# A change to a kernel

A Trainium2 kernel in raw Bass. Each change is traced through the code before it is run; then its result is given, and at the end why.

## The inputs

From the reference program:

~~~python
D_MODEL = 1024
BATCH = 1
SEQ = 512
DEPTH = 1
DEC_BATCH = 1
DEC_SEQ = 64
PAST_LEN = 512
CHUNK = 64
SB_HEAD_DIM = 64
SB_HEADS = D_MODEL // 128
SB_WIDTH = SB_HEADS * SB_HEAD_DIM
SB_QBLOCK = 128
LRU_WIDTH = D_MODEL // 2
LRU_BLOCKS = 8
LRU_BLOCK_DIM = LRU_WIDTH // LRU_BLOCKS
LRU_C = 8.0
CONV_W = 4
SSM_INNER = D_MODEL // 2
SSM_HEAD_DIM = 64
SSM_HEADS = SSM_INNER // SSM_HEAD_DIM
SSM_GROUPS = 2
SSM_HPG = SSM_HEADS // SSM_GROUPS
SSM_STATE = 128
SSM_CONV_DIM = SSM_INNER + 2 * SSM_GROUPS * SSM_STATE
MIX_WIDTH = SB_WIDTH + LRU_WIDTH + SSM_INNER
N_BRANCH = 3
IN_SPLITS = (SB_WIDTH, 2 * SB_WIDTH, 3 * SB_WIDTH,
             3 * SB_WIDTH + LRU_WIDTH, 3 * SB_WIDTH + 2 * LRU_WIDTH,
             3 * SB_WIDTH + 2 * LRU_WIDTH + SSM_INNER,
             3 * SB_WIDTH + 2 * LRU_WIDTH + SSM_INNER + SSM_CONV_DIM)
IN_PROJ_WIDTH = IN_SPLITS[-1] + SSM_HEADS
N_EXPERT_GROUPS = 4
EXPERTS_PER_GROUP = 8
N_EXPERTS = N_EXPERT_GROUPS * EXPERTS_PER_GROUP
~~~

The reference program's inputs, by name, type and shape:

~~~text
x_prompt: float32 [1, 512, 1024]
x_sample: float32 [1, 64, 1024]
cache_sb_k: float32 [1, 1, 512, 8, 64]
cache_sb_v: float32 [1, 1, 512, 8, 64]
state_lru_conv: float32 [1, 1, 3, 512]
state_lru_h: float32 [1, 1, 512]
state_ssm_conv: float32 [1, 1, 3, 1024]
state_ssm_h: float32 [1, 1, 8, 64, 128]
g_mix: float32 [1, 1024]
w_in: float32 [1, 1024, 4104]
w_gate: float32 [1, 1024, 3072]
b_gate: float32 [1, 3072]
w_branch_out: float32 [1, 1536, 1024]
w_out: float32 [1, 1024, 1024]
lru_conv_w: float32 [1, 4, 512]
lru_conv_b: float32 [1, 512]
lru_w_a: float32 [1, 8, 64, 64]
lru_b_a: float32 [1, 512]
lru_w_x: float32 [1, 8, 64, 64]
lru_b_x: float32 [1, 512]
lru_lambda: float32 [1, 512]
ssm_conv_w: float32 [1, 4, 1024]
ssm_conv_b: float32 [1, 1024]
ssm_dt_bias: float32 [1, 8]
ssm_a_log: float32 [1, 8]
ssm_d: float32 [1, 8]
ssm_norm_g: float32 [1, 512]
g_ffn: float32 [1, 1024]
w_router_group: float32 [1, 1024, 4]
b_router_group: float32 [1, 4]
w_router_expert: float32 [1, 1024, 32]
b_router_expert: float32 [1, 32]
w_expert_gate: float32 [1, 32, 1024, 512]
w_expert_up: float32 [1, 32, 1024, 512]
w_expert_down: float32 [1, 32, 512, 1024]
g_final: float32 [1024]
~~~

## The kernel

This version passes the check below. Parts that the changes do not touch are left out, as marked.

~~~python
from contextlib import ExitStack
import concourse.bass as bass
from concourse import mybir
F32 = mybir.dt.float32
F32R = mybir.dt.float32r
I32 = mybir.dt.int32
U32 = mybir.dt.uint32
ALU = mybir.AluOpType
ACT = mybir.ActivationFunctionType
AXX = mybir.AxisListType.X
P = 128
D = 1024
SEQ = 512
DEC = 64
PAST = 512
T = SEQ + DEC
HALF = T // 2
KD = D // P
TT = [(t * P, P) for t in range(SEQ // P)] + [(SEQ, DEC)]
NT = len(TT)
# ... lines 21 to 23 left out
KB = SEQ // P
W = 512
# ... lines 26 to 33 left out
SAMP = SEQ + GAP
# ... lines 35 to 40 left out
NG = 4
EPG = 8
NE = NG * EPG
DE = D // 2
BLK = 64
NA = T * 2
OVB = NA // (BLK + 1) + 1
OVB += OVB % 2
EPAIRS = NE // 2
OPAIRS = OVB // 2
NPC = EPAIRS + OPAIRS
# ... lines 52 to 64 left out
ROUND = 12582912.0
# ... lines 66 to 79 left out
NSLOT = 4
ITEMS = [("v", c, t, 0, 0) for ts in ((0, 1), (2,), (3,), (4,)) for c in range(2) for t in ts]
# ... lines 82 to 101 left out
OUT0 = len(ITEMS)
for _t in range(NT):
    ITEMS += [("o", _t, q, UIX[("out", 256 * q)], 0) for q in range(4)]
DVE_KINDS = ("k", "b", "o")
# ... lines 106 to 116 left out
SLOT, BEFORE, ARRIVAL = {0: 0, 1: FIRST_SLOT, 2: FIRST_SLOT + 1}, {0: None, 1: None, 2: None}, {0: 1, 1: 1, 2: 1}
# ... lines 118 to 125 left out
        _s = min((0, 2), key=lambda s: max(_free[s], _free[s + 1]))
    elif _u in (26, 28, OUTU + 1, OUTU + 3):
        _s = SLOT[_u - 1] + 1
    else:
        _s = min(range(NSLOT), key=lambda s: _free[s])
# ... lines 131 to 145 left out
    _e = 1 if _it[0] in DVE_KINDS else 0
# ... lines 147 to 154 left out
def job(item, *what):
    JOBS.setdefault(item, []).append((what[0], what[1:]))
for _u in SPLITS:
    job(SPLIT_AT[_u], "split", _u)
for _t in range(2, NT):
# ... lines 160 to 169 left out
for _s in range(MIX1 - MIX0):
# ... lines 171 to 190 left out
for _t in range(NT):
# ... lines 192 to 197 left out
    _s = MIX1 + SSD0 + 8 * _c
# ... lines 199 to 203 left out
for _i, _s in enumerate((26, 28)):
    job(MIX1 + _s, "mix_split", 1, _i)
for _t, _s in enumerate((34, 40, 48, 56, 63)):
    job(MIX1 + _s, "mix_split", 2, _t)
for _c in range(KD):
    for _h in range(2):
        job(min(IDX[("b", _c, _h, 2)] + 2, OUT0), "merged_split", _c, _h)
# ... lines 211 to 223 stand in the diff
    del JOBS[_i]
def trunk_and_experts(nc, a, o):
    ctx = ExitStack()
    with ctx:
# ... lines 228 to 236 left out
        def take(n):
            cut[0] += n
            assert cut[0] <= ARENA, cut[0]
            return cut[0] - n
        def at(off, *dims):
            n = 1
            for d in dims:
                n *= d
            v = arena[:, off:off + n]
            if len(dims) == 2:
                v = v.rearrange("p (a b) -> p a b", a=dims[0])
            if len(dims) == 3:
                v = v.rearrange("p (a b c) -> p a b c", a=dims[0], b=dims[1])
            return v
        def region(name, off, n, dt=F32R):
            return nc.alloc_sbuf_tensor_at(name, [P, n], dt, offset=arena_at + 4 * off)[:, :]
        ident, u_incl, u_strict, neg_l, neg_ones, ones, att_mask, ssd_mask = (
            at(take(P), P) for _ in range(8))
        cpar = at(take(NPAR), NPAR)
        cst = at(take(NST), NST)
        rowc = at(take(60), 60)
# ... lines 258 to 264 left out
        merged_off = take(KD * T)
# ... lines 266 to 280 left out
        early = region("early", early_off, NSLOT * 2048, F32)
# ... lines 282 to 315 left out
        first = region("first", cut[0], 2 * 2048, F32)
# ... lines 317 to 364 left out
        wexp_off = front
# ... lines 366 to 368 left out
        u2_off = take(2 * D)
        u2 = [at(u2_off + D * i, D) for i in range(2)]
# ... lines 371 to 377 stand in the diff
        iota_pf = at(u2T_off + D + OVB * NE + P, P)
        g_ffn_off = take(D)
        g_ffn = at(g_ffn_off, D)
        lg = at(take(NT * 36), NT, 36)
        v_top = [at(take(NT), NT) for _ in range(2)]
        masked_off = take(2 * NT * NE)
        e_masked = at(masked_off, NT, NE)
        e_cand = at(masked_off + NT * NE, NT, NE)
        picked = at(masked_off, 2, NT, NE)
        hot_off = take(2 * NT * NE)
        e_hot = [at(hot_off + NT * NE * s, NT, NE) for s in range(2)]
        both_hot = at(hot_off, 2, NT, NE)
# ... lines 390 to 400 stand in the diff
        tok_no = at(take(NT * P), NT * P).bitcast(I32)
        cut[0] = merged_off
# ... lines 403 to 410 left out
        y_high = region("y_high", y_off, D)
        y_rest = region("y_rest", g_ffn_off, D)
# ... lines 413 to 420 stand in the diff
            for d in dims:
                n *= d
            cs[0] += n
            assert cs[0] <= small + SMALL
            return at(cs[0] - n, *dims)
# ... lines 426 to 439 left out
        ss2 = tiny(8)
        rs2 = tiny(8)
# ... lines 442 to 448 stand in the diff
        iota_f = tiny(NE)
        tok_id = tiny(NT).bitcast(I32)
        iota_i = tiny(NE).bitcast(I32)
        tok_f = tiny(NT)
        tab = tiny(NPC).bitcast(I32)
        slot_tok = tiny(NPC)
        slot_weight = tiny(NPC)
        weight_now = tiny(1)
        idx_now = tiny(1).bitcast(I32)
        over_total = tiny(1).bitcast(I32)
        over_expert = tiny(OVB).bitcast(I32)
# ... lines 460 to 462 left out
        zb = ps("zb", [P, 2, 512])
        zz = [za, zb]
        oa = ps("oa", [P, 512])
        ms = ps("ms", [P, 512])
# ... lines 467 to 469 left out
        names = """
            route_ps route_in routed mix_high mix_rest vp_in consts gmix_in ut_u ut_h high_r rest_r wdt_r
            gb_zero par_in bc_in kp_in par_up ssq_r var_r std_r xn_r pe_par xt_ps ut_r pj_full pj_act pj_dve
            kp_ps kp_r ko_ps ko_r dt_ps dt_raw dt_r z_r nab_r ln_e l_r sp_r zw_r s_sum w_r_ o_r o_out
# ... lines 474 to 480 stand in the diff
        x_in = [sem(f"x_in{t}") for t in range(NT)]
        wg_in = [sem(f"wg_in{s}") for s in range(2)]
        ko_out = [sem(f"ko_out{s}") for s in range(2)]
        u2_out = [sem(f"u2_out{s}") for s in range(2)]
# ... lines 485 to 510 left out
        def _(sp):
# ... lines 512 to 553 left out
            def load(kind, i, first, second, turn=0):
# ... lines 555 to 558 left out
                if i is not None:
                    sp.wait_ge(S[used], i - before + 1)
                k = (DE if kind == "down" else D) // P
                for j, w in enumerate((first, second)):
                    half = dst[:, k * j:k * (j + 1), :].rearrange("p k f -> p (k f)").unsqueeze(1)
                    sp.dma_start(half, expert_w(name, w)).then_inc(arrived, 16)
            def expert_w(name, e):
                return a[name][0].rearrange("e (p k) f -> p e (k f)", p=P)[:, bass.ds(e, 1), :]
            sp.wait_ge(S["gm_r"], 4 * KD)
            sp.wait_ge(S["so_out"], 32)
# ... lines 569 to 576 stand in the diff
            load("gate", None, 1, 1 + EPAIRS, 1)
            with sp.Fori(0, EPAIRS // 2 - 1) as ii:
                for turn in range(2):
# ... lines 580 to 582 left out
                    load("down", i + 1, i + 1, i + 1 + EPAIRS)
# ... lines 584 to 590 stand in the diff
                    more.enter_context(sp.If(total > j))
# ... lines 592 to 596 left out
            for t, (o0, n) in enumerate(TT):
                sp.wait_ge(S["fin_r"], t + 1)
                dst = o["y_p"][0, o0:o0 + n, :] if t < NT - 1 else o["y_s"][0]
                sp.dma_start(dst, h[0:n, t, :]).then_inc(S["fin_out"], 16)
            sp.wait_ge(S["fin_out"], 16 * NT)
# ... lines 602 to 607 left out
        def _(pe):
# ... lines 609 to 889 left out
            def ffn_turn(t):
                o0, n = TT[t]
                z = zz[t % 2]
                pe.wait_ge(S["u2_r"], t + 1)
                if t >= 2:
                    pe.wait_ge(S["u2t_r"], t - 1)
                for k in range(KD):
# ... lines 897 to 902 stand in the diff
                pe.wait_ge(S["u2t_r"], t + 1)
                for k in range(KD):
                    m = pe.matmul(ms[0:n, t * 36:(t + 1) * 36], u2T[t % 2][:, k, 0:n], w_r[:, k, :],
                                  start=k == 0, stop=k == KD - 1)
                m.then_inc(S["lg_ps"], 1)
# ... lines 908 to 925 left out
            def scatter_over(j):
                for k in range(2 * NT):
# ... lines 928 to 932 left out
                    if k < 2:
                        pe.wait_ge(S["sc_r"], 2 * NT * (EPAIRS - 1))
# ... lines 935 to 941 left out
            def expert_pair(i, turn, before=True, over=None, first=False):
                mix = before and over is None
                pe.wait_ge(S["xg_in"], (i + 1) * 16)
# ... lines 945 to 951 stand in the diff
                                     xg.rearrange("s (p k) -> s k p", k=KD)[:, k, :], ident)
# ... lines 953 to 980 left out
                for q, done in enumerate(("down_a", "down_b")):
                    if before:
                        pe.wait_ge(S["yl_r"], 2 * i + q - 1)
                    for k in range(DE // P):
                        for j in range(2):
                            m = pe.matmul(zb[j * BLK:(j + 1) * BLK, q, :], hidT[:, k, j * BLK:(j + 1) * BLK],
# ... lines 987 to 1012 stand in the diff
            for n in range(NITEM + 1):
                for name, args in JOBS.get(n, []):
                    if name in steps:
# ... lines 1016 to 1033 stand in the diff
        @block.scalar
        def _(act):
            act.dma_start(st_a[0:KD, :], a["g_mix"][0].rearrange("(r p) -> r p", p=P)).then_inc(S["gmix_in"], 16)
            def x_norm(t):
# ... lines 1038 to 1267 left out
            def ffn_turn(t):
                o0, n = TT[t]
                act.wait_ge(S["u2_r"], t + 1)
                act.dma_start(u2d[o0:o0 + n, :], u2[t % 2][0:n, :]).then_inc(u2_out[t % 2], 16)
                act.wait_ge(S["u2t_ps"], t + 1)
                if t >= 2:
                    act.wait_ge(S["lg_ps"], t - 1)
                act.activation(u2T[t % 2][:, :, 0:n], zz[t % 2][:, :, :].rearrange("p a (b l) -> p (a b) l", l=P)
                               [:, :, 0:n], ACT.Copy).then_inc(S["u2t_r"], 1)
            def routing():
                act.wait_ge(S["fexp_in"], 1)
                act.activation(for_exp, for_exp, ACT.Exp).then_inc(S["fexp_r"], 1)
# ... lines 1280 to 1335 left out
            expert_pair(0, (0, 0), before=False)
            expert_pair(1, (1, 0))
# ... lines 1338 to 1344 stand in the diff
                    more.enter_context(act.If(total > j))
# ... lines 1346 to 1352 left out
        def bc(v, *shape):
            return v.to_broadcast(list(shape))
        @block.vector
        def _(dve):
            links = [0]
            def link(ins):
                links[0] += 1
                ins.then_inc(S["dve_c"], 1)
                dve.wait_ge(S["dve_c"], links[0])
# ... lines 1362 to 1625 left out
            def ssd_turn(c):
# ... lines 1627 to 1629 left out
                dve.tensor_tensor(out_mix[2][:, :, o0:o0 + n], oa[:, :].rearrange("p (j l) -> p j l", j=WT)[:, :, 0:n],
                                  bc(cpar[:, g:g + 4].unsqueeze(2), P, WT, n), ALU.mult).then_inc(S["oc_r"], 1)
            def ffn_norm(t):
# ... lines 1633 to 1638 left out
                if t == 0:
# ... lines 1640 to 1652 stand in the diff
                return bc(v.unsqueeze(1), P, k, v.shape[-1])
            def one_hot(ts, dst, values, top, cand, key, keys):
                nt, k = ts.stop - ts.start, values.shape[-1]
                dst, values, cand = (v[:, ts] for v in (dst, values, cand))
                top, key = top[:, ts], key[:, ts]
                def wide(v):
                    return bc(v.unsqueeze(2), P, nt, k)
                link(dve.tensor_reduce(top, values, AXX, ALU.max))
                link(dve.tensor_tensor(cand, values, wide(top), ALU.is_equal))
# ... lines 1662 to 1781 stand in the diff
                    n = TT[t][1]
# ... lines 1783 to 1787 left out
            def add_over(j):
                for k in range(2 * NT):
# ... lines 1790 to 1792 left out
                    if j == 0:
                        dve.wait_ge(S["sc_r"], 2 * NT * (EPAIRS - 2) + k + 1)
# ... lines 1795 to 1797 left out
            def expert_pair(i, turn, before=True, over=None, first=False):
                mix = before and over is None
                behind = not first
# ... lines 1801 to 1806 stand in the diff
                dve.scalar_tensor_tensor(out=gate_t, in0=gate_t, scalar=1.0, in1=za[:, 0, :],
# ... lines 1808 to 1837 left out
            def final_norm(t):
# ... lines 1839 to 1841 left out
                dve.wait_ge(S["gains_in"], 32)
                link(dve.reciprocal(rs3[0:n, t:t + 1], rs3[0:n, t:t + 1]))
# ... lines 1844 to 1852 stand in the diff
            x_turn(1)
# ... lines 1854 to 1858 left out
            for n in range(NITEM + 1):
                for name, args in JOBS.get(n, []):
                    if name in steps:
# ... lines 1862 to 1878 stand in the diff
            for t in range(NT):
# ... lines 1880 to 1885 left out
        def _(pool):
# ... lines 1887 to 2041 left out
                    pool.tensor_tensor(v, v, gtmp[k % 2], ALU.add).then_inc(S["gm_r"], 1)
            def ffn_norm(t):
                n = TT[t][1]
                if t == 0:
                    pool.wait_ge(S["gm_r"], 4 * KD)
                    pool.wait_ge(S["so_out"], 32)
                    pool.dma_start(g_ffn, a["g_ffn"][0:1, :].partition_broadcast(P)).then_inc(S["gains_in"], 16)
            steps = {f.__name__: f for f in (att_after, lru, ssd_decay, ssd_exp, ssd_mix, ffn_norm)}
            for n in range(NITEM + 1):
                if n == MIX1:
                    lru_weights()
                for name, args in JOBS.get(n, []):
                    if name in steps:
# ... lines 2055 to 2065 stand in the diff
            def expert_pair(i, turn, before=True):
# ... lines 2067 to 2087 stand in the diff
        ("lru_conv_p", (1, 1, GAP, W)), ("lru_h_p", (1, 1, W)), ("ssm_conv_p", (1, 1, GAP, XBC)),
        ("ssm_h_p", (1, 1, HEADS, HD, STATE)),
# ... lines 2090 to 2106 left out
~~~

## The check

Each version is built for the chip and then run in the instruction-level simulator with its race detector on. The run must end, and the outputs must be finite and agree with the reference within bounds. A version can fail by a data race, a semaphore race, a deadlock, NaN or inf, wrong values, a read of memory that it has not written, or a refusal by the build. The simulator fills memory that was never written with NaN and refuses most reads of bytes that still belong to an earlier tile.

## Change 1, to the kernel above

~~~diff
--- before.py
+++ after.py
@@ -211,13 +211,29 @@
 job(MIX1 + SSD0 + 4, "tails_turn", 0)
 job(MIX1 + SSD0 + 8 * 3 + 7, "state_out", 0)
 job(MIX1 + SSD0 + 8 * 4 + 7, "state_out", 1)
-for _t in range(NT):
-    job(OUT0 + 4 * (_t + 1), "ffn_norm", _t)
-    job(OUT0 + 4 * (_t + 1) + 2, "ffn_turn", _t)
-NEARLY = 3
+for _t in range(NT - 1):
+    _s = OUT0 + 4 * (_t + 1)
+    job(_s, "ffn_norm", _t)
+    job(_s + 2, "ffn_turn", _t)
+    _l = 3 if _t < NT - 2 else 2
+    job(_s + _l, "logits", _t)
+    if _t < NT - 2:
+        job(_s + 4, "pick_group", _t)
+        job(_s + 5, "pick_first", _t)
+        job(_s + 6, "pick_second", _t)
+        job(_s + 7, "ranks", _t)
+        job(_s + 7, "place_tile", _t)
+    else:
+        job(_s + 2, "pick_group", _t)
+        job(_s + 3, "pick_first", _t)
+_e = OUT0 + 4 * NT
+for _w in (("pick_second", NT - 2), ("ranks", NT - 2), ("ffn_norm", NT - 1), ("place_tile", NT - 2), ("hots", 0, NT - 1),
+           ("ffn_turn", NT - 1), ("logits", NT - 1), ("table", 0, NT - 1), ("pick_group", NT - 1),
+           ("pick_first", NT - 1), ("pick_second", NT - 1), ("ranks", NT - 1), ("place_tile", NT - 1),
+           ("hots", NT - 1, NT), ("table", NT - 1, NT), ("slots", 0), ("weights", 0)):
+    job(_e, *_w)
 NBANK = 4
 NMIX = 2 + NT
-job(OUT0 + 4 * NEARLY + 5, "early", 0)
 NITEM = len(ITEMS)
 for _i, _j in [(k, v) for k, v in JOBS.items() if k > NITEM]:
     JOBS.setdefault(NITEM, []).extend(_j)
@@ -371,7 +387,8 @@
         u2T_off = take(2 * D)
         u2T = [at(u2T_off + D * i, KD, P) for i in range(2)]
         place_hot = at(merged_off + D, 2 * NT, P)
-        col_hot = at(merged_off + D + 2 * NT * P, 2 * NT, NPC)
+        col_hot = at(merged_off + D + 2 * NT * P, 2 * NT, EPAIRS)
+        col_weight = at(merged_off + D + 2 * NT * (P + EPAIRS), 2 * NT, EPAIRS)
         g_fin = at(u2T_off, D)
         over_cmp = at(u2T_off + D, OVB, NE)
         iota_p = at(u2T_off + D + OVB * NE, P).bitcast(I32)
@@ -390,11 +407,13 @@
         hot_sum = at(take(NT * NE), NT, NE)
         g_cand = at(take(NT * NG), NT, NG)
         g_hot = at(take(NT * NG), NT, NG)
-        g_max, g_key, e_key, p_sel = (at(take(NT), NT) for _ in range(4))
+        g_max, g_key, p_sel = (at(take(NT), NT) for _ in range(3))
+        e_key = at(take(2 * NT), NT, 2)
         for_exp = at(take(NT * NG + NT), NT * NG + NT)
         tile_base = at(take((NT + 1) * NE), NT + 1, NE)
         n_over, over_incl, over_start = (at(take(NE), NE) for _ in range(3))
-        rank, first, expert, blk_no, place, col, side, is_over, div = (at(take(2 * NT), 2, NT) for _ in range(9))
+        rank, first, twice, place, col, side, is_over, div = (at(take(2 * NT), NT, 2) for _ in range(8))
+        even = at(take(EPAIRS), EPAIRS)
         eid = at(take(OVB), OVB)
         take(-cut[0] % 8)
         slot_hot = region("slot_hot", take(NT * P), NT * P)
@@ -413,8 +432,9 @@
         over_high = region("over_high", u2_off, D)
         over_rest = region("over_rest", u2_off + D, D)
         over_hot = region("over_hot", u2T_off + D, NT * P)
+        over_place = at(merged_off + D, 2 * NT, P)
+        over_col, over_weight = (at(merged_off + D + 2 * NT * (P + OPAIRS * i), 2 * NT, OPAIRS) for i in range(2))
         square = [at(wexp_off + 16384 + 512 * i, 512) for i in range(2 * NT)]
-        col_weight = at(merged_off + D + 2 * NT * P + 2 * NT * NPC, 2 * NT, NPC)
         cs = [small]
         def tiny(*dims):
             n = 1
@@ -442,7 +462,7 @@
         w_r = tiny(KD, 36)
         w_dt_hr = region("w_dt_high_r", small, KD * 8).rearrange("p (k n) -> p k n", k=KD)
         w_dt_rr = region("w_dt_rest_r", w_dt_off, KD * 8).rearrange("p (k n) -> p k n", k=KD)
-        w_sel = tiny(2, NT)
+        w_sel = tiny(NT, 2)
         ss3 = tiny(2, NT)
         rs3 = tiny(8)
         rev = tiny(NE)
@@ -474,7 +494,7 @@
             masked conv_c silu_t silu_r turn_ps turn_r lruw_in lruw_z lru_ps lru_tr lru_ac lru_gt lru_m2
             lru_mu lru_h ob_r hs_ps hs_r td_r dec_ps acs_r d_r ea_r em_r e_r m_r xdt_r xdd_r tz_r mix_ps
             hcd_r h_r y0_r y1_r y2_r yg_r ssy_r vy_r sy_r yn_r yt_ps oc_r so_ps so_r so_out v_out tl_out
-            tl_ps tl_r gm_r gains_in u2_r u2t_ps u2t_r lg_ps lg_r ids_r fexp_in fexp_r idx_r idx_seen xg_in
+            tl_ps tl_r gm_r gains_in u2_r u2t_ps u2t_r lg_ps lg_r ids_r fexp_in fexp_r idx_r idx_seen over_c xg_in
             xt2_ps xt2_a xt2_d wu_in wd_in gate_done up_done gate_th gate_mul hid_r hidt_ps hidt_r down_a
             down_b yh_r yl_r hot_r sc_ps sc_r over_ps over_r fin_r fin_out dve_c pool_c sp_dve sp_act lru_pool side_dma""".split()
         S = {n: sem(n) for n in names}
@@ -569,8 +589,6 @@
             sp.wait_ge(S["tl_out"], 16 * 6)
             load("gate", None, 0, EPAIRS)
             sp.wait_ge(S["pj_full"], NITEM)
-            for s in range(2):
-                sp.wait_ge(u2_out[s], 16 * ((NT + 1 - s) // 2))
             load("up", None, 0, EPAIRS)
             load("down", None, 0, EPAIRS)
             sp.wait_ge(S["xg_in"], 16)
@@ -584,7 +602,7 @@
             last = EPAIRS - 1
             load("up", last, last, last + EPAIRS)
             load("down", last, last, last + EPAIRS)
-            sp.wait_ge(S["routed"], 2)
+            sp.wait_ge(S["routed"], 3)
             total = sp.value_load(over_total[0:1, 0:1], min_val=0, max_val=OVB)
             with ExitStack() as more:
                 for j in range(OPAIRS):
@@ -897,6 +915,8 @@
                     m = pe.transpose(z[:, k // 4, (k % 4) * P:(k % 4) * P + n], u2[t % 2][0:n, k * P:(k + 1) * P],
                                      ident[0:n, 0:n])
                 m.then_inc(S["u2t_ps"], 1)
+            def logits(t):
+                o0, n = TT[t]
                 if t == 0:
                     pe.wait_ge(S["side_dma"], 32)
                     pe.wait_ge(S["so_r"], 2)
@@ -945,7 +965,7 @@
                 if before:
                     pe.wait_ge(S["hidt_r"], i)
                 else:
-                    pe.wait_ge(S["routed"], 3)
+                    pe.wait_ge(S["routed"], 2)
                 for k in range(KD):
                     z = oa if k < KD // 2 else ms
                     m = pe.transpose(z[:, (k % 4) * P:(k % 4 + 1) * P],
@@ -987,26 +1007,37 @@
                                           w_d[:, j * (DE // P) + k, q * 512:(q + 1) * 512],
                                           start=k == 0, stop=k == DE // P - 1)
                     m.then_inc(S[done], 1)
-            def ranks():
-                pe.wait_ge(S["route_in"], 1)
-                pe.matmul(ms[:, 0:NT * NE], u_strict, hot_sum, start=True, stop=False)
-                pe.matmul(ms[:, 0:NT * NE], ones, tile_base[:, 0:NT, :], start=False, stop=True)
-                pe.matmul(ms[:, NT * NE:(NT + 1) * NE], ones, tile_base[:, NT, :], start=True, stop=True
-                          ).then_inc(S["route_ps"], 1)
-            def table():
-                pe.wait_ge(S["route_in"], 2)
+            def ranks(t):
+                pe.wait_ge(S["route_in"], t + 1 if t < NT - 1 else NT + 1)
+                cols = slice(t * NE, (t + 1) * NE)
+                pe.matmul(oa[:, cols], u_strict, hot_sum[:, t, :], start=True, stop=False)
+                m = pe.matmul(oa[:, cols], ones, tile_base[:, t, :], start=False, stop=True)
+                if t == NT - 1:
+                    m = pe.matmul(oa[:, NT * NE:(NT + 1) * NE], ones, tile_base[:, NT, :], start=True, stop=True)
+                m.then_inc(S["route_ps"], 1)
+            def table(lo, hi):
+                pe.wait_ge(S["route_in"], NT if hi < NT else NT + 2)
+                for c in range(2 * lo, 2 * hi):
+                    m = pe.matmul(zb[:, 0, 0:EPAIRS], place_hot[:, c, :], col_hot[:, c, :], start=c == 0,
+                                  stop=c == 2 * NT - 1)
+                if hi == NT:
+                    m.then_inc(S["route_ps"], 1)
+            def weights(_):
+                pe.wait_ge(S["route_in"], NT + 3)
                 for c in range(2 * NT):
-                    m = pe.matmul(ms[:, 0:NPC], place_hot[:, c, :], col_hot[:, c, :], start=c == 0,
+                    m = pe.matmul(zb[:, 1, 0:EPAIRS], place_hot[:, c, :], col_weight[:, c, :], start=c == 0,
                                   stop=c == 2 * NT - 1)
                 m.then_inc(S["route_ps"], 1)
-                pe.wait_ge(S["route_in"], 3)
-                for c in range(2 * NT):
-                    m = pe.matmul(ms[:, P:P + NPC], place_hot[:, c, :], col_weight[:, c, :], start=c == 0,
-                                  stop=c == 2 * NT - 1)
+            def over_tables():
+                pe.wait_ge(S["route_in"], NT + 4)
+                for q, cols in enumerate((over_col, over_weight)):
+                    for c in range(2 * NT):
+                        m = pe.matmul(zb[:, q, 0:OPAIRS], over_place[:, c, :], cols[:, c, :], start=c == 0,
+                                      stop=c == 2 * NT - 1)
                 m.then_inc(S["route_ps"], 1)
             steps = {f.__name__: f for f in (past_keys, keys_out, dt_turn, att_scores, att_after, att_values,
                                              state_in, ssm_turn, lru, ssd_decay, ssd_mix, ssd_turn, tails_turn,
-                                             state_out, ffn_turn, params, x_turn)}
+                                             state_out, ffn_turn, logits, ranks, table, weights, params, x_turn)}
             x_turn(0)
             gain_turn()
             x_turn(1)
@@ -1016,18 +1047,18 @@
                         steps[name](*args)
                 if n < NITEM:
                     item(n)
-            ranks()
-            table()
             expert_pair(0, (0, 0), before=False)
             expert_pair(1, (1, 0), first=True)
             with pe.Fori(1, EPAIRS // 2) as ii:
                 expert_pair(2 * ii, (0, ii))
                 expert_pair(2 * ii + 1, (1, ii))
-            pe.wait_ge(S["routed"], 2)
+            pe.wait_ge(S["routed"], 3)
             total = pe.value_load(over_total[0:1, 0:1], min_val=0, max_val=OVB)
             with ExitStack() as more:
                 for j in range(OPAIRS):
                     more.enter_context(pe.If(total > j))
+                    if j == 0:
+                        over_tables()
                     expert_pair(EPAIRS + j, ((EPAIRS + j) % 2, (EPAIRS + j) // 2), over=j)
                     scatter_over(j)
             scatter(EPAIRS - 1, range(2 * NT))
@@ -1338,7 +1369,7 @@
             with act.Fori(1, EPAIRS // 2) as ii:
                 expert_pair(2 * ii, (0, ii))
                 expert_pair(2 * ii + 1, (1, ii))
-            act.wait_ge(S["routed"], 2)
+            act.wait_ge(S["routed"], 3)
             total = act.value_load(over_total[0:1, 0:1], min_val=0, max_val=OVB)
             with ExitStack() as more:
                 for j in range(OPAIRS):
@@ -1640,13 +1671,6 @@
                     dve.wait_ge(S["gains_in"], 16)
                 dve.scalar_tensor_tensor(out=u2[t % 2][0:n, :], in0=h[0:n, t, :], scalar=rs2[0:n, t:t + 1],
                                          in1=g_ffn[0:n, :], op0=ALU.mult, op1=ALU.mult).then_inc(S["u2_r"], 1)
-            def ffn_turn(t):
-                n = TT[t][1]
-                if t == 0:
-                    link(dve.memset(lg, 0.0))
-                dve.wait_ge(S["lg_ps"], t + 1)
-                dve.tensor_tensor(lg[0:n, t, :], ms[0:n, t * 36:(t + 1) * 36], rowc[0:n, 24:60], ALU.add
-                                  ).then_inc(S["lg_r"], 1)
             def per(v, k):
                 return bc(v.unsqueeze(2), P, NT, k)
             def across(v, k=NT):
@@ -1662,120 +1686,148 @@
                 link(dve.tensor_tensor(cand, cand, across(keys, nt), ALU.mult))
                 link(dve.tensor_reduce(key, cand, AXX, ALU.max))
                 link(dve.tensor_tensor(dst, across(keys, nt), wide(key), ALU.is_equal))
-            def choose(ts):
-                g_lg, e_lg = lg[:, :, 0:NG], lg[:, :, NG:NG + NE]
-                dve.wait_ge(S["lg_r"], ts.stop)
-                if ts.start == 0:
+            def pick_group(t):
+                n = TT[t][1]
+                ts = slice(t, t + 1)
+                if t == 0:
                     dve.wait_ge(S["ids_r"], 1)
                     dve.tensor_copy(iota_f, iota_i)
                     dve.tensor_scalar(tok_f, tok_id, 1.0, None, ALU.add)
-                    link(dve.tensor_scalar(rev, iota_i, -1.0, float(NE), ALU.mult, ALU.add))
+                    dve.tensor_scalar(even, iota_i[:, 0:EPAIRS], 2.0, None, ALU.mult)
+                    dve.memset(tile_base[:, 0, :], 0.0)
+                    dve.tensor_scalar(rev, iota_i, -1.0, float(NE), ALU.mult, ALU.add)
+                    link(dve.memset(lg, 0.0))
                     link(dve.memset(tok_f[DEC:P, NT - 1:NT], 0.0))
-                one_hot(ts, g_hot, g_lg, g_max, g_cand, g_key, rev[:, 0:NG])
+                dve.wait_ge(S["lg_ps"], t + 1)
+                dve.tensor_tensor(lg[0:n, t, :], ms[0:n, t * 36:(t + 1) * 36], rowc[0:n, 24:60], ALU.add
+                                  ).then_inc(S["lg_r"], 1)
+                dve.wait_ge(S["lg_r"], t + 1)
+                one_hot(ts, g_hot, lg[:, :, 0:NG], g_max, g_cand, g_key, rev[:, 0:NG])
                 link(dve.tensor_scalar(g_cand[:, ts], g_hot[:, ts], BIG, -BIG, ALU.mult, ALU.add))
-                for t in range(ts.start, ts.stop):
-                    m = dve.tensor_tensor(e_masked[:, t, :].rearrange("p (g e) -> p g e", g=NG),
-                                          e_lg[:, t, :].rearrange("p (g e) -> p g e", g=NG),
-                                          bc(g_cand[:, t, :].unsqueeze(2), P, NG, EPG), ALU.add)
-                link(m)
-                one_hot(ts, e_hot[0], e_masked, v_top[0], e_cand, e_key, rev)
+                link(dve.tensor_tensor(e_masked[:, t, :].rearrange("p (g e) -> p g e", g=NG),
+                                       lg[:, t, NG:NG + NE].rearrange("p (g e) -> p g e", g=NG),
+                                       bc(g_cand[:, t, :].unsqueeze(2), P, NG, EPG), ALU.add))
+            def pick_first(t):
+                ts = slice(t, t + 1)
+                one_hot(ts, e_hot[0], e_masked, v_top[0], e_cand, e_key[:, :, 0], rev)
                 link(dve.scalar_tensor_tensor(out=e_masked[:, ts], in0=e_hot[0][:, ts], scalar=-BIG,
                                               in1=e_masked[:, ts], op0=ALU.mult, op1=ALU.add))
-                one_hot(ts, e_hot[1], e_masked, v_top[1], e_cand, e_key, rev)
-                if ts.stop == NT:
+            def pick_second(t):
+                ts = slice(t, t + 1)
+                one_hot(ts, e_hot[1], e_masked, v_top[1], e_cand, e_key[:, :, 1], rev)
+                if t == NT - 1:
                     for s in range(2):
-                        m = dve.memset(e_hot[s][DEC:P, NT - 1, :], 0.0)
+                        m = dve.memset(e_hot[s][DEC:P, t, :], 0.0)
                     link(m)
-                else:
-                    link(dve.memset(tile_base[:, 0, :], 0.0))
-                link(dve.tensor_tensor(hot_sum[:, ts], e_hot[0][:, ts], e_hot[1][:, ts], ALU.add))
-                for t in range(ts.start, ts.stop):
-                    m = dve.tensor_tensor(tile_base[:, t + 1, :], tile_base[:, t, :], hot_sum[:, t, :], ALU.add)
-                    if t < NT - 1:
-                        link(m)
-                if ts.stop == NT:
-                    m.then_inc(S["route_in"], 1)
-            def early(_):
-                choose(slice(0, NEARLY))
-            def floor_div(dst, src, d):
-                link(dve.tensor_scalar(dst, src, 1.0 / d, 0.5 / d - 0.5, ALU.mult, ALU.add))
-                link(dve.tensor_scalar(dst, dst, ROUND, None, ALU.add))
-                link(dve.tensor_scalar(dst, dst, ROUND, None, ALU.subtract))
-            def routing():
-                g_lg = lg[:, :, 0:NG]
-                choose(slice(NEARLY, NT))
-                dve.wait_ge(S["ids_r"], 2)
-                dve.tensor_copy(iota_pf, iota_p)
-                dve.tensor_tensor(for_exp[:, 0:NT * NG].rearrange("p (t g) -> p t g", t=NT), g_lg, per(g_max, NG),
-                                  ALU.subtract)
+                link(dve.tensor_tensor(hot_sum[:, t, :], e_hot[0][:, t, :], e_hot[1][:, t, :], ALU.add))
+                dve.tensor_tensor(tile_base[:, t + 1, :], tile_base[:, t, :], hot_sum[:, t, :], ALU.add
+                                  ).then_inc(S["route_in"], 1)
+                link(dve.tensor_scalar(twice[:, t, :], e_key[:, t, :], -2.0, 2.0 * NE, ALU.mult, ALU.add))
+                link(dve.tensor_scalar(side[:, t, :], twice[:, t, :], 2.0 * EPAIRS, None, ALU.is_ge))
+                link(dve.scalar_tensor_tensor(out=col[:, t, :], in0=side[:, t, :], scalar=-2.0 * EPAIRS,
+                                              in1=twice[:, t, :], op0=ALU.mult, op1=ALU.add))
+            def place_tile(t):
+                dve.wait_ge(S["route_ps"], t + 1)
+                link(dve.tensor_tensor(picked[:, :, t, :], both_hot[:, :, t, :],
+                                       bc(oa[:, t * NE:(t + 1) * NE].unsqueeze(1), P, 2, NE), ALU.mult))
+                link(dve.tensor_reduce(rank[:, t, :], picked[:, :, t, :], AXX, ALU.add))
+                dve.scalar_tensor_tensor(out=place[:, t, :], in0=side[:, t, :], scalar=float(BLK), in1=rank[:, t, :],
+                                         op0=ALU.mult, op1=ALU.add)
+                link(dve.scalar_tensor_tensor(out=col[:, t, :], in0=rank[:, t, :], scalar=float(BLK),
+                                              in1=col[:, t, :], op0=ALU.is_ge, op1=ALU.add))
+            def flat(v):
+                return v.rearrange("p t s -> p (t s)")
+            def hots(lo, hi):
+                cs, k = slice(2 * lo, 2 * hi), 2 * (hi - lo)
+                if lo == 0:
+                    dve.wait_ge(S["ids_r"], 2)
+                    dve.wait_ge(S["pj_full"], NITEM)
+                    link(dve.tensor_copy(iota_pf, iota_p))
+                dve.tensor_tensor(place_hot[:, cs], bc(iota_pf.unsqueeze(1), P, k, P),
+                                  bc(flat(place)[:, cs].unsqueeze(2), P, k, P), ALU.is_equal)
+                link(dve.tensor_tensor(col_hot[:, cs], bc(even.unsqueeze(1), P, k, EPAIRS),
+                                       bc(flat(col)[:, cs].unsqueeze(2), P, k, EPAIRS), ALU.is_equal))
+                c4 = col_hot.rearrange("p (t s) c -> p t (s c)", s=2)[:, lo:hi]
+                dve.tensor_tensor(c4, c4, bc(tok_f[:, lo:hi].unsqueeze(2), P, hi - lo, 2 * EPAIRS), ALU.mult
+                                  ).then_inc(S["route_in"], 1)
+            def slots(_):
+                dve.tensor_tensor(for_exp[:, 0:NT * NG].rearrange("p (t g) -> p t g", t=NT), lg[:, :, 0:NG],
+                                  per(g_max, NG), ALU.subtract)
                 dve.tensor_tensor(for_exp[:, NT * NG:], v_top[1], v_top[0], ALU.subtract).then_inc(S["fexp_in"], 1)
-                def pick(dst, v):
-                    link(dve.tensor_tensor(picked, both_hot, bc(v, P, 2, NT, NE), ALU.mult))
-                    link(dve.tensor_reduce(dst, picked, AXX, ALU.add))
-                def each(v):
-                    return v.unsqueeze(1).unsqueeze(1)
-                pick(expert, each(iota_f))
-                link(dve.tensor_scalar(side, expert, float(EPAIRS), None, ALU.is_ge))
-                link(dve.scalar_tensor_tensor(out=col, in0=side, scalar=-float(EPAIRS), in1=expert,
-                                              op0=ALU.mult, op1=ALU.add))
-                dve.wait_ge(S["route_ps"], 1)
-                pick(rank, ms[:, 0:NT * NE].rearrange("p (t e) -> p t e", t=NT).unsqueeze(1))
-                link(dve.tensor_scalar(n_over, ms[:, NT * NE:(NT + 1) * NE], -1.0, None, ALU.add))
+                dve.wait_ge(S["route_ps"], NT + 1)
+                dve.tensor_scalar(tab[:, 0:EPAIRS], zb[:, 0, 0:EPAIRS], -1.0, 0.0, ALU.add, ALU.max
+                                  ).then_inc(S["routed"], 1)
+                dve.tensor_copy(slot_tok[:, 0:EPAIRS], zb[:, 0, 0:EPAIRS])
+                dve.tensor_scalar(n_over, oa[:, NT * NE:(NT + 1) * NE], -1.0, None, ALU.add)
+            def weights(_):
+                dve.wait_ge(S["fexp_r"], 1)
+                link(dve.tensor_reduce(p_sel, for_exp[:, 0:NT * NG].rearrange("p (t g) -> p t g", t=NT), AXX,
+                                       ALU.add))
+                link(dve.tensor_scalar(w_sel[:, :, 0], for_exp[:, NT * NG:], 1.0, None, ALU.add))
+                link(dve.tensor_tensor(w_sel[:, :, 0], w_sel[:, :, 0], p_sel, ALU.mult))
+                link(dve.reciprocal(w_sel[:, :, 0], w_sel[:, :, 0]))
+                link(dve.tensor_tensor(w_sel[:, :, 1], w_sel[:, :, 0], for_exp[:, NT * NG:], ALU.mult))
+                link(dve.tensor_tensor(col_weight, bc(even.unsqueeze(1), P, 2 * NT, EPAIRS),
+                                       bc(flat(col).unsqueeze(2), P, 2 * NT, EPAIRS), ALU.is_equal))
+                dve.memset(w_sel[DEC:P, NT - 1, :], 0.0)
+                link(dve.memset(slot_weight, 0.0))
+                dve.tensor_tensor(col_weight, col_weight, bc(flat(w_sel).unsqueeze(2), P, 2 * NT, EPAIRS), ALU.mult
+                                  ).then_inc(S["route_in"], 1)
+                dve.wait_ge(S["route_ps"], NT + 2)
+                dve.tensor_copy(slot_weight[:, 0:EPAIRS], zb[:, 1, 0:EPAIRS]).then_inc(S["routed"], 1)
+                dve.wait_ge(S["routed"], 2)
+            def floor_div(dst, src, d, then=link):
+                then(dve.tensor_scalar(dst, src, 1.0 / d, 0.5 / d - 0.5, ALU.mult, ALU.add))
+                then(dve.tensor_scalar(dst, dst, ROUND, None, ALU.add))
+                then(dve.tensor_scalar(dst, dst, ROUND, None, ALU.subtract))
+            def over_counts():
                 floor_div(n_over, n_over, BLK)
                 link(dve.tensor_scalar(n_over, n_over, 0.0, None, ALU.max))
                 link(dve.tensor_tensor_scan(over_incl, ones[:, 0:NE], n_over, 0.0, ALU.mult, ALU.add))
-                link(dve.tensor_tensor(over_start, over_incl, n_over, ALU.subtract))
-                pick(first, each(over_start))
-                floor_div(div, rank, BLK)
-                link(dve.scalar_tensor_tensor(out=place, in0=div, scalar=-float(BLK), in1=rank,
-                                              op0=ALU.mult, op1=ALU.add))
-                link(dve.tensor_scalar(is_over, div, 0.0, None, ALU.is_gt))
-                link(dve.scalar_tensor_tensor(out=first, in0=first, scalar=-1.0, in1=div, op0=ALU.add, op1=ALU.add))
-                link(dve.tensor_scalar(div, first, float(OPAIRS), None, ALU.is_ge))
-                link(dve.scalar_tensor_tensor(out=first, in0=div, scalar=-float(OPAIRS), in1=first,
-                                              op0=ALU.mult, op1=ALU.add))
-                link(dve.tensor_scalar(first, first, float(EPAIRS), None, ALU.add))
-                for own, over in ((side, div), (col, first)):
-                    link(dve.tensor_tensor(over, over, own, ALU.subtract))
-                    link(dve.tensor_tensor(over, over, is_over, ALU.mult))
-                    link(dve.tensor_tensor(own, own, over, ALU.add))
-                link(dve.scalar_tensor_tensor(out=place, in0=side, scalar=float(BLK), in1=place,
-                                              op0=ALU.mult, op1=ALU.add))
-                flat = [v.rearrange("p s t -> p (s t)") for v in (place, col)]
-                k2 = 2 * NT
-                dve.tensor_tensor(place_hot, bc(iota_pf.unsqueeze(1), P, k2, P), bc(flat[0].unsqueeze(2), P, k2, P),
-                                  ALU.is_equal)
-                link(dve.tensor_tensor(col_hot, bc(iota_f[:, 0:NPC].unsqueeze(1), P, k2, NPC),
-                                       bc(flat[1].unsqueeze(2), P, k2, NPC), ALU.is_equal))
-                c4 = col_hot.rearrange("p (s t) c -> p s t c", s=2)
-                for s_ in range(2):
-                    m = dve.tensor_tensor(c4[:, s_], c4[:, s_], per(tok_f, NPC), ALU.mult)
-                m.then_inc(S["route_in"], 1)
-                dve.wait_ge(S["route_ps"], 2)
-                dve.tensor_scalar(tab, ms[:, 0:NPC], -1.0, 0.0, ALU.add, ALU.max).then_inc(S["routed"], 1)
-                dve.tensor_copy(slot_tok, ms[:, 0:NPC])
+                dve.tensor_tensor(over_start, over_incl, n_over, ALU.subtract)
                 link(dve.tensor_tensor(over_cmp, bc(over_incl.unsqueeze(1), P, OVB, NE),
                                        bc(iota_f[:, 0:OVB].unsqueeze(2), P, OVB, NE), ALU.is_le))
                 link(dve.tensor_reduce(eid, over_cmp, AXX, ALU.add))
                 dve.tensor_scalar(over_expert, eid, float(NE - 1), None, ALU.min)
                 dve.tensor_copy(over_total, over_incl[:, NE - 1:NE]).then_inc(S["routed"], 1)
-                dve.wait_ge(S["fexp_r"], 1)
-                link(dve.tensor_reduce(p_sel, for_exp[:, 0:NT * NG].rearrange("p (t g) -> p t g", t=NT), AXX,
-                                       ALU.add))
-                link(dve.tensor_scalar(w_sel[:, 0, :], for_exp[:, NT * NG:], 1.0, None, ALU.add))
-                link(dve.tensor_tensor(w_sel[:, 0, :], w_sel[:, 0, :], p_sel, ALU.mult))
-                link(dve.reciprocal(w_sel[:, 0, :], w_sel[:, 0, :]))
-                link(dve.tensor_tensor(w_sel[:, 1, :], w_sel[:, 0, :], for_exp[:, NT * NG:], ALU.mult))
-                dve.tensor_tensor(col_weight, bc(iota_f[:, 0:NPC].unsqueeze(1), P, k2, NPC),
-                                  bc(flat[1].unsqueeze(2), P, k2, NPC), ALU.is_equal)
-                w4 = col_weight.rearrange("p (s t) c -> p s t c", s=2)
-                link(dve.memset(w_sel[DEC:P, :, NT - 1], 0.0))
-                for s_ in range(2):
-                    m = dve.tensor_tensor(w4[:, s_], w4[:, s_], per(w_sel[:, s_, :], NPC), ALU.mult)
-                m.then_inc(S["route_in"], 1)
-                dve.wait_ge(S["route_ps"], 3)
-                dve.tensor_copy(slot_weight, ms[:, P:P + NPC]).then_inc(S["routed"], 1)
-                dve.wait_ge(S["routed"], 3)
+            steps_over = [0]
+            def step(ins):
+                steps_over[0] += 1
+                ins.then_inc(S["over_c"], 1)
+                dve.wait_ge(S["over_c"], steps_over[0])
+            def over_tables():
+                step(dve.tensor_tensor(picked, both_hot, bc(over_start.unsqueeze(1).unsqueeze(1), P, 2, NT, NE),
+                                       ALU.mult))
+                step(dve.tensor_reduce(first.rearrange("p t s -> p s t"), picked, AXX, ALU.add))
+                floor_div(div, rank, BLK, step)
+                step(dve.scalar_tensor_tensor(out=place, in0=div, scalar=-float(BLK), in1=rank,
+                                              op0=ALU.mult, op1=ALU.add))
+                step(dve.tensor_scalar(is_over, div, 0.0, None, ALU.is_gt))
+                step(dve.scalar_tensor_tensor(out=first, in0=first, scalar=-1.0, in1=div, op0=ALU.add, op1=ALU.add))
+                step(dve.tensor_scalar(side, first, float(OPAIRS), None, ALU.is_ge))
+                step(dve.scalar_tensor_tensor(out=first, in0=side, scalar=-float(OPAIRS), in1=first,
+                                              op0=ALU.mult, op1=ALU.add))
+                step(dve.scalar_tensor_tensor(out=col, in0=first, scalar=1.0, in1=is_over, op0=ALU.add, op1=ALU.mult))
+                step(dve.tensor_scalar(col, col, -1.0, None, ALU.add))
+                step(dve.scalar_tensor_tensor(out=place, in0=side, scalar=float(BLK), in1=place,
+                                              op0=ALU.mult, op1=ALU.add))
+                k2 = 2 * NT
+                dve.tensor_tensor(over_place, bc(iota_pf.unsqueeze(1), P, k2, P),
+                                  bc(flat(place).unsqueeze(2), P, k2, P), ALU.is_equal)
+                for dst in (over_col, over_weight):
+                    m = dve.tensor_tensor(dst, bc(iota_f[:, 0:OPAIRS].unsqueeze(1), P, k2, OPAIRS),
+                                          bc(flat(col).unsqueeze(2), P, k2, OPAIRS), ALU.is_equal)
+                step(m)
+                c4 = over_col.rearrange("p (t s) c -> p t (s c)", s=2)
+                dve.tensor_tensor(c4, c4, bc(tok_f.unsqueeze(2), P, NT, 2 * OPAIRS), ALU.mult)
+                dve.tensor_tensor(over_weight, over_weight, bc(flat(w_sel).unsqueeze(2), P, k2, OPAIRS), ALU.mult
+                                  ).then_inc(S["route_in"], 1)
+                dve.wait_ge(S["route_ps"], NT + 3)
+                cols = slice(EPAIRS, NPC)
+                dve.tensor_scalar(tab[:, cols], zb[:, 0, 0:OPAIRS], -1.0, 0.0, ALU.add, ALU.max)
+                dve.tensor_copy(slot_tok[:, cols], zb[:, 0, 0:OPAIRS])
+                dve.tensor_copy(slot_weight[:, cols], zb[:, 1, 0:OPAIRS]).then_inc(S["routed"], 1)
+                dve.wait_ge(S["routed"], 4)
             def add(i, parts, behind=True):
                 for k in parts:
                     q, t = divmod(k, NT)
@@ -1801,6 +1853,8 @@
                 dve.wait_ge(S["xt2_ps"], i + 1)
                 dve.tensor_copy(xT[:, KD // 2:KD, :], ms[:, :].rearrange("p (k l) -> p k l", k=4)
                                 ).then_inc(S["xt2_d"], 1)
+                if not before:
+                    over_counts()
                 if mix:
                     add(i - 1, range(6), behind)
                 dve.wait_ge(S["gate_th"], i + 1)
@@ -1844,9 +1898,9 @@
                 dve.scalar_tensor_tensor(out=hv, in0=hv, scalar=rs3[0:n, t:t + 1], in1=g_fin[0:n, :],
                                          op0=ALU.mult, op1=ALU.mult).then_inc(S["fin_r"], 1)
             steps = {f.__name__: f for f in (past_keys, dt_turn, att_scores, att_soft, conv, silu, ssm_turn, lru,
-                                             lru_scan, ssd_decay, ssd_exp, ssd_mix, ssd_norm, ssd_turn, ffn_norm, ffn_turn,
-                                             split, mix_split, merged_split, params, early, x_turn, u_split,
-                                             x_norm)}
+                                             lru_scan, ssd_decay, ssd_exp, ssd_mix, ssd_norm, ssd_turn, ffn_norm,
+                                             split, mix_split, merged_split, params, x_turn, u_split, x_norm,
+                                             pick_group, pick_first, pick_second, place_tile, hots, slots, weights)}
             x_norm(0)
             x_norm(1)
             x_turn(0)
@@ -1862,17 +1916,18 @@
                         steps[name](*args)
                 if n < NITEM:
                     item(n)
-            routing()
             expert_pair(0, (0, 0), before=False)
             expert_pair(1, (1, 0), first=True)
             with dve.Fori(1, EPAIRS // 2) as ii:
                 expert_pair(2 * ii, (0, ii))
                 expert_pair(2 * ii + 1, (1, ii))
-            dve.wait_ge(S["routed"], 2)
+            dve.wait_ge(S["routed"], 3)
             total = dve.value_load(over_total[0:1, 0:1], min_val=0, max_val=OVB)
             with ExitStack() as more:
                 for j in range(OPAIRS):
                     more.enter_context(dve.If(total > j))
+                    if j == 0:
+                        over_tables()
                     expert_pair(EPAIRS + j, ((EPAIRS + j) % 2, (EPAIRS + j) // 2), over=j)
                     add_over(j)
             add(EPAIRS - 1, range(NT))
@@ -2055,11 +2110,12 @@
                         steps[name](*args)
                 if n < NITEM:
                     item(n)
+            pool.wait_ge(S["lg_ps"], NT - 1)
+            pool.iota(tok_no, [[1, NT * P]], base=1, channel_multiplier=0)
+            pool.iota(iota_p, [[1, P]], base=0, channel_multiplier=0).then_inc(S["ids_r"], 1)
             pool.wait_ge(S["lg_ps"], NT)
             pool.dma_start(g_fin, a["g_final"].rearrange("(o d) -> o d", o=1).partition_broadcast(P)
                            ).then_inc(S["gains_in"], 16)
-            pool.iota(tok_no, [[1, NT * P]], base=1, channel_multiplier=0)
-            pool.iota(iota_p, [[1, P]], base=0, channel_multiplier=0).then_inc(S["ids_r"], 1)
             pool.wait_ge(S["routed"], 1)
             for s in range(2):
                 pool.wait_ge(u2_out[s], 16 * ((NT + 1 - s) // 2))
@@ -2067,21 +2123,26 @@
                 if before:
                     pool.wait_ge(S["xg_in"], i * 16)
                     pool.wait_ge(S["xt2_ps"], i)
-                pool.tensor_copy(idx_now, tab[:, bass.ds(i, 1)]).then_inc(S["idx_r"], 1)
+                if before:
+                    pool.tensor_copy(idx_now, tab[:, bass.ds(i, 1)]).then_inc(S["idx_r"], 1)
+                else:
+                    pool.sem_inc(S["idx_r"], 1)
                 pool.wait_ge(S["idx_r"], i + 1)
                 pool.sem_inc(S["idx_seen"], 1)
                 pool.indirect_dma_start(out=xg, out_offset=None, in_=u2d, in_offset=bass.IndirectOffsetOnAxis(
-                    ap=idx_now, axis=0)).then_inc(S["xg_in"], 16)
+                    ap=idx_now if before else tab[:, 0:1], axis=0)).then_inc(S["xg_in"], 16)
             expert_pair(0, (0, 0), before=False)
             expert_pair(1, (1, 0))
             with pool.Fori(1, EPAIRS // 2) as ii:
                 expert_pair(2 * ii, (0, ii))
                 expert_pair(2 * ii + 1, (1, ii))
-            pool.wait_ge(S["routed"], 2)
+            pool.wait_ge(S["routed"], 3)
             total = pool.value_load(over_total[0:1, 0:1], min_val=0, max_val=OVB)
             with ExitStack() as more:
                 for j in range(OPAIRS):
                     more.enter_context(pool.If(total > j))
+                    if j == 0:
+                        pool.wait_ge(S["routed"], 4)
                     expert_pair(EPAIRS + j, ((EPAIRS + j) % 2, (EPAIRS + j) // 2))
 OUTS = [("y_p", (1, SEQ, D)), ("y_s", (1, DEC, D)),
         ("k_p", (1, 1, SEQ, HEADS, HD)), ("v_p", (1, 1, SEQ, HEADS, HD)),
~~~

### Trace

1. Hunks in order.
 - Jobs: `ffn_norm/ffn_turn/early` become per-tile `logits, pick_group, pick_first, pick_second, ranks, place_tile`, plus a tail list at `_e`.
 - Layout: `col_hot` is EPAIRS wide; `col_weight` moves; new `even`, `twice`, `over_place/over_col/over_weight`; `e_key`, `rank`, `place` and `w_sel` become (NT, 2).
 - Semaphores: new `over_c`.
 - SP: `u2_out` waits dropped; `routed` 2 becomes 3.
 - PE: `logits` split off; `ranks` in `oa`; tables in `zb`; `over_tables` in the If.
 - ACT: `routed` 3.
 - DVE: routing rewritten in pieces; `over_counts` in pair 0; `over_tables` in the If.
 - Pool: iotas earlier; first gather indexes `tab[:, 0:1]`; `routed` 4 before overflow gathers.

2. Job positions, NT=5, OUT0=0 relative, NITEM=20.
 - t=0: norm 4, turn 6, logits 7, pick_group 8, first 9, second 10, ranks and place 11.
 - t=2: norm 12, turn 14, logits 15, group 16, first 17, second 18, ranks and place 19.
 - t=3: norm 16, turn and logits 18, group 18, first 19. `_e`=20.
 - At 16 the list holds `pick_group(2)` before `ffn_norm(3)`, since the t=2 iteration appends first.
 - At 18 `pick_second(2)` precedes `pick_group(3)`. At 19 `place_tile(2)` precedes `pick_first(3)`. No job exceeds 20.

3. `route_in`: all increments come from DVE.
 - `pick_second(0..3)` gives 1..4, `hots(0,4)` 5, `pick_second(4)` 6, `hots(4,5)` 7, `weights` 8, `over_tables` 9.
 - PE waits: `ranks(t)` t+1 and, for t=4, NT+1=6; `table(0,4)` 5; `table(4,5)` 7; `weights` 8; `over_tables` 9. All match.
 - `route_ps`: ranks 1..5, full table 6, weights 7, over 8. DVE waits t+1, 6, 7, 8. They match.

4. Does the tail cycle?
 - DVE at 20: `pick_second(3)`, `ffn_norm(4)`, `place_tile(3)` (needs `ranks(3)`), `hots(0,4)`, `pick_group(4)` (needs `lg_ps` 5), and so on.
 - PE at 20: `ranks(3)`, `table(0,4)`, `ffn_turn(4)`, `logits(4)`, `ranks(4)`, `table(4,5)`, `weights`. Each PE wait on `route_in` or `u2_r` names an earlier DVE job; those on `u2t_r` name ACT's `ffn_turn`.
 - `hots` needs `ids_r` 2. Pool gives that after `lg_ps` NT-1=4, which `logits(3)` raised.
 - `weights` needs `fexp_r`, raised by ACT `routing` from `fexp_in`, which `slots` sends. No cycle.

5. Is `ms` written by `logits(t+1)` while DVE reads it? `logits(t+1)` follows `u2_r` t+2, which DVE raises in `ffn_norm(t+1)`, after `pick_group(t)` and its `lg_r` wait. Closed.

6. `oa`: `ranks(t+1)` waits for `pick_second(t+1)`, which follows `place_tile(t)`, whose `oa` read is inside `link`.
 - `n_over` reads `oa` in `slots`. PE next touches `oa` in pair 0 after `pe.wait_ge(S["routed"], 2)`, which follows on DVE.
 - Each rank group is start then stop, so a later `first_mm` clearing the bank's bits harms no open group.
 - Whether a projection item also uses `oa` lies in omitted lines.

7. `zb`: `table(0, 4)` opens a group in bank 0 that `table(4, 5)` finishes. The Trainium skill's PSUM page warns that another start in that bank would make the sum overwrite.
 - Between them PE runs `ffn_turn(4)` in `zz[0]`=za, `logits(4)` in ms and `ranks(4)` in oa. None starts in `zb` bank 0.
 - The earlier `ffn_turn(3)` used zb; `logits(3)` waits `u2t_r` 4, so ACT has read it.
 - `weights` writes bank 1 while `slots` reads bank 0: separate banks.

8. Arithmetic. `one_hot` leaves key=32-e; `twice`=64-2·key=2e.
 - e=20: side=1, col=40-32=8, matching `even[4]`. e=3: col=6, column 3.
 - rank 70 adds 1, making col odd, so no even column matches and the token leaves the first table. Rank 63 stays. `place`=64·side+rank.
 - Padding rows of tile 4: e_hot zero, rank 0, `tok_f` and `w_sel` zeroed.
 - Overflow: rank 70 gives div 1, place 6, first=start-1+1; col=(first+1)·1-1. Without overflow col=-1, which matches nothing.

9. Aliases: `picked` covers `e_masked` and `e_cand`. `place_tile(t)` writes only slice t, after `pick_second(t)`, and `pick_group(t+1)` writes slice t+1. The values `v_top` and `e_key` are saved elsewhere.
 - Pool's early `iota_p` lies in u2T[1]. OVB=18, so it sits at D+576..704 and `iota_pf` at 704..832; u2T[1] was last read by `logits(3)`, hence `lg_ps` 4 suffices.
 - `over_hot` covers D..D+640, so `iota_pf` survives to `over_tables`; `over_cmp` was consumed in pair 0.

10. `place_hot` ends at merged+2304, `col_hot` at 2464, `col_weight` at 2624, inside KD·T=4608. DVE waits `pj_full` NITEM before writing. The first gather writes `xg`; PE starts the experts only after `routed` 2, when the tables have been read. If `xg` lies below merged+D it does not touch them; its line is omitted.

11. `over_place` (merged 1024..2304) and the two tables (to 2484) are written while pair 15's results live. Does this hit `y_high`?
 - `y_off` is in omitted lines, so this cannot be closed on the page.
 - For the pair's other buffers: DVE reaches here after its part of pair 15. Pair 16's writers follow PE's `over_tables`, because Pool's gather waits `routed` 4.
 - `zb` of pair 16 is written only after DVE's work on that pair, so the reads `zb[:, 0, 0:OPAIRS]` are done.

12. First writes. `tab` columns 0..15 come from `slots`, 16..24 from `over_tables`; Pool reads the latter after `routed` 4. `slot_weight` is memset. `even`, `rev` and `iota_f` come before two links. `first` is filled through its transposed view before use. `tile_base[0]` is memset in `pick_group(0)`.
 - `over_start` is unlinked but two linked DVE instructions follow.
 - `step` counts on `over_c` because the branch may not run; `links` thus stays true for `final_norm`.
 - `over_counts` uses `link` only in pair 0, outside the Fori.

13. Pool pair 0: `sem_inc` on `idx_r` gives 1 and the wait is 1; pair 1's copy gives 2. `tab[:, 0:1]` is a [P, 1] int32 operand written before `routed` 1, and no later write touches column 0.

14. SP drops the `u2_out` waits before `load("up")`. Pool still waits for `u2_out` before the gather, so `u2d` is ordered. `load` targets expert weight buffers; u2 is taken after them with its own `take(2 * D)`. `pj_full` NITEM covers PE's weight reads. Nothing printed shows another reader there.

15. Space: the arena grows by +5 (keys), -10 (nine arrays to eight), +16 (`even`), about 11 words before `take(-cut[0] % 8)`. The assert's total cannot be formed.

16. Weighing: no printed count, bank or alias fails. The riskiest access is `over_place` over the experts' working area, ordered on the PE side by `pe.wait_ge(S["route_in"], NT + 4)` and on Pool by `pool.wait_ge(S["routed"], 4)`; `y_off` and the projection banks remain unseen. The forecast is a pass.

Verdict before the run: it passes the check (chance of passing: 71 in 100).

### Result

The version passed the check. It also gave the right result on a Trainium2 chip.

## Why change 1 passed

A near version deadlocked:

~~~text
DeadlockException: Deadlock detected!
simulate(): machine quiescent with 8 timeline(s) still parked — deadlock:
  Core 0: DVE waits for an instruction of its own.
  The program has branches, so an instruction said to be still to come may never run.
  Core 0: DVE is stuck at I-10553 (TensorScalarPtr, kernel.py:1893): dve_c (Sem230) is 257 and must be >= 271. DVE I-10561 (Reciprocal, kernel.py:1892) would add 1, but comes 5 instructions after this wait, on the same engine; 3 more instructions would add to it.
[cut]
~~~

From that version to this one (the hunks that bear on the fault; one other is left out):

~~~diff
--- before.py
+++ after.py
@@ -495,5 +495,5 @@
             lru_mu lru_h ob_r hs_ps hs_r td_r dec_ps acs_r d_r ea_r em_r e_r m_r xdt_r xdd_r tz_r mix_ps
             hcd_r h_r y0_r y1_r y2_r yg_r ssy_r vy_r sy_r yn_r yt_ps oc_r so_ps so_r so_out v_out tl_out
-            tl_ps tl_r gm_r gains_in u2_r u2t_ps u2t_r lg_ps lg_r ids_r fexp_in fexp_r idx_r idx_seen xg_in
+            tl_ps tl_r gm_r gains_in u2_r u2t_ps u2t_r lg_ps lg_r ids_r fexp_in fexp_r idx_r idx_seen over_c xg_in
             xt2_ps xt2_a xt2_d wu_in wd_in gate_done up_done gate_th gate_mul hid_r hidt_ps hidt_r down_a
             down_b yh_r yl_r hot_r sc_ps sc_r over_ps over_r fin_r fin_out dve_c pool_c sp_dve sp_act lru_pool side_dma""".split()
@@ -1777,8 +1777,8 @@
                 dve.tensor_copy(slot_weight[:, 0:EPAIRS], zb[:, 1, 0:EPAIRS]).then_inc(S["routed"], 1)
                 dve.wait_ge(S["routed"], 2)
-            def floor_div(dst, src, d):
-                link(dve.tensor_scalar(dst, src, 1.0 / d, 0.5 / d - 0.5, ALU.mult, ALU.add))
-                link(dve.tensor_scalar(dst, dst, ROUND, None, ALU.add))
-                link(dve.tensor_scalar(dst, dst, ROUND, None, ALU.subtract))
+            def floor_div(dst, src, d, then=link):
+                then(dve.tensor_scalar(dst, src, 1.0 / d, 0.5 / d - 0.5, ALU.mult, ALU.add))
+                then(dve.tensor_scalar(dst, dst, ROUND, None, ALU.add))
+                then(dve.tensor_scalar(dst, dst, ROUND, None, ALU.subtract))
             def over_counts():
                 floor_div(n_over, n_over, BLK)
@@ -1791,19 +1791,24 @@
                 dve.tensor_scalar(over_expert, eid, float(NE - 1), None, ALU.min)
                 dve.tensor_copy(over_total, over_incl[:, NE - 1:NE]).then_inc(S["routed"], 1)
+            steps_over = [0]
+            def step(ins):
+                steps_over[0] += 1
+                ins.then_inc(S["over_c"], 1)
+                dve.wait_ge(S["over_c"], steps_over[0])
             def over_tables():
-                link(dve.tensor_tensor(picked, both_hot, bc(over_start.unsqueeze(1).unsqueeze(1), P, 2, NT, NE),
+                step(dve.tensor_tensor(picked, both_hot, bc(over_start.unsqueeze(1).unsqueeze(1), P, 2, NT, NE),
                                        ALU.mult))
-                link(dve.tensor_reduce(first.rearrange("p t s -> p s t"), picked, AXX, ALU.add))
-                floor_div(div, rank, BLK)
-                link(dve.scalar_tensor_tensor(out=place, in0=div, scalar=-float(BLK), in1=rank,
+                step(dve.tensor_reduce(first.rearrange("p t s -> p s t"), picked, AXX, ALU.add))
+                floor_div(div, rank, BLK, step)
+                step(dve.scalar_tensor_tensor(out=place, in0=div, scalar=-float(BLK), in1=rank,
                                               op0=ALU.mult, op1=ALU.add))
-                link(dve.tensor_scalar(is_over, div, 0.0, None, ALU.is_gt))
-                link(dve.scalar_tensor_tensor(out=first, in0=first, scalar=-1.0, in1=div, op0=ALU.add, op1=ALU.add))
-                link(dve.tensor_scalar(side, first, float(OPAIRS), None, ALU.is_ge))
-                link(dve.scalar_tensor_tensor(out=first, in0=side, scalar=-float(OPAIRS), in1=first,
+                step(dve.tensor_scalar(is_over, div, 0.0, None, ALU.is_gt))
+                step(dve.scalar_tensor_tensor(out=first, in0=first, scalar=-1.0, in1=div, op0=ALU.add, op1=ALU.add))
+                step(dve.tensor_scalar(side, first, float(OPAIRS), None, ALU.is_ge))
+                step(dve.scalar_tensor_tensor(out=first, in0=side, scalar=-float(OPAIRS), in1=first,
                                               op0=ALU.mult, op1=ALU.add))
-                link(dve.scalar_tensor_tensor(out=col, in0=first, scalar=1.0, in1=is_over, op0=ALU.add, op1=ALU.mult))
-                link(dve.tensor_scalar(col, col, -1.0, None, ALU.add))
-                link(dve.scalar_tensor_tensor(out=place, in0=side, scalar=float(BLK), in1=place,
+                step(dve.scalar_tensor_tensor(out=col, in0=first, scalar=1.0, in1=is_over, op0=ALU.add, op1=ALU.mult))
+                step(dve.tensor_scalar(col, col, -1.0, None, ALU.add))
+                step(dve.scalar_tensor_tensor(out=place, in0=side, scalar=float(BLK), in1=place,
                                               op0=ALU.mult, op1=ALU.add))
                 k2 = 2 * NT
@@ -1813,5 +1818,5 @@
                     m = dve.tensor_tensor(dst, bc(iota_f[:, 0:OPAIRS].unsqueeze(1), P, k2, OPAIRS),
                                           bc(flat(col).unsqueeze(2), P, k2, OPAIRS), ALU.is_equal)
-                link(m)
+                step(m)
                 c4 = over_col.rearrange("p (t s) c -> p t (s c)", s=2)
                 dve.tensor_tensor(c4, c4, bc(tok_f.unsqueeze(2), P, NT, 2 * OPAIRS), ALU.mult)
~~~

The near version's fault lay in the overflow work. `link` counts in Python while the program is built: `links[0] += 1`, then `dve.wait_ge(S["dve_c"], links[0])`. An instruction inside `dve.If(total > j)` raises that count even when the branch is skipped at run time, and `final_norm` links again after it.

In the near version `over_tables` made 14 `link` calls: two on `picked` and `first`, three in `floor_div`, eight on `place`, `is_over`, `first`, `side`, `first`, `col`, `col`, `place`, and one on `m`. Its message has `dve_c` at 257 where 271 is required, exactly 14 short, and places the next adder, a `Reciprocal`, behind the wait. In `final_norm` the wait after `dve.reciprocal` could therefore never be met. The gap fits a skipped overflow branch; the message itself says only that a program with branches may never run an instruction.

This version counts those steps on `over_c` through `step`, and `floor_div(div, rank, BLK, step)` passes it on. The waits on `over_c` stand in the same branch as their increments, so a skipped branch leaves `dve_c` true. `over_counts` keeps `link`, but runs unconditionally in pair 0. The rule comes from the code and the message: a build-time count that waits outside the branch rely on must not include increments that a branch may skip.

The trace in hindsight. Step 12 decided it: "`step` counts on `over_c` because the branch may not run" is the protection that the near version lacked. Recounted numbers hold: NITEM 20 relative to OUT0, `route_in` to 9, `route_ps` to 8, OVB 18, the tables to 2484, eleven words of growth before `take(-cut[0] % 8)`. Steps 4 and 7 misplace one job. The tail list puts `("table", 0, NT - 1)` after `("logits", NT - 1)`, so PE runs `ranks(3)`, `ffn_turn(4)`, `logits(4)` and then `table(0, 4)`, and only `ranks(4)` stands between the two halves of the table. Their conclusions hold all the same: each PE wait on `route_in` still names an earlier DVE job, and `ranks(4)` starts nothing in `zb`.

Steps 6, 10, 11 and 15 left doubts on omitted lines: other uses of `oa`, the place of `xg`, `y_off` and the arena total. The pass settles the arena total, and `oa` and `xg` for this run. Step 16 ranked `over_place` riskiest; the near run's gap makes a skipped overflow branch likely, so that access was likely not run.

To carry over. When code that uses a build-time running semaphore count moves into a run-time `If`, check that the skipped path still satisfies every later wait on that semaphore, or that the branch counts on a semaphore of its own.
